# A change to a kernel

A Trainium2 kernel in raw Bass. Each change is traced through the code before it is run; then its result is given, and at the end why.

## The inputs

From the reference program:

~~~python
D_MODEL = 1024
BATCH = 1
SEQ = 1024
DEPTH = 1
DEC_BATCH = 1
DEC_SEQ = 64
PAST_LEN = 2048
CHUNK = 64
Q_BLOCK = 128
A_HEADS = 8
NOPE_DIM = 64
ROPE_DIM = 32
V_DIM = 64
Q_LORA = 384
KV_LORA = 256
ROPE_THETA = 10000.0
SM_SCALE = (NOPE_DIM + ROPE_DIM) ** -0.5
R_HEADS = 8
R_HEAD_DIM = 64
R_WIDTH = R_HEADS * R_HEAD_DIM
DECAY_LORA = 64
AAA_LORA = 64
GATE_LORA = 128
RW_COLS = 3 * R_WIDTH + DECAY_LORA + AAA_LORA + GATE_LORA
MLA_COLS = Q_LORA + KV_LORA + ROPE_DIM
IN_COLS = MLA_COLS + RW_COLS
D_MIX = A_HEADS * V_DIM + R_WIDTH
D_FF = -(-8 * D_MODEL // (3 * 256)) * 256
RMS_EPS = 1e-6
LNX_EPS = 64e-5
kernel_name = 'hybrid_mla_rwkv7_stream_step'
~~~

The reference program's inputs, by name, type and shape:

~~~text
x_prompt: float32 [1, 1024, 1024]
x_sample: float32 [1, 64, 1024]
c_prompt: float32 [1, 1024]
c_sample: float32 [1, 1024]
cache_ckv: float32 [1, 1, 2048, 256]
cache_krope: float32 [1, 1, 2048, 32]
state_wkv: float32 [1, 1, 8, 64, 64]
state_shift: float32 [1, 1, 1792]
ada_w: float32 [1, 1024, 6144]
ada_b: float32 [1, 6144]
norm_g: float32 [1, 4, 1024]
w_in: float32 [1, 1024, 2464]
q_norm_g: float32 [1, 384]
kv_norm_g: float32 [1, 256]
w_uq: float32 [1, 384, 768]
w_uk: float32 [1, 256, 8, 64]
w_uv: float32 [1, 256, 8, 64]
rw_mu: float32 [1, 1792]
rw_w0: float32 [1, 512]
rw_w2: float32 [1, 64, 512]
rw_a0: float32 [1, 512]
rw_a2: float32 [1, 64, 512]
rw_g2: float32 [1, 128, 512]
rw_kk: float32 [1, 512]
rw_ka: float32 [1, 512]
rw_rk: float32 [1, 8, 64]
lnx_g: float32 [1, 512]
lnx_b: float32 [1, 512]
w_out: float32 [1, 1024, 1024]
w_gate: float32 [1, 1024, 2816]
w_up: float32 [1, 1024, 2816]
w_down: float32 [1, 2816, 1024]
~~~

## The kernel

This version passes the check below. Parts that the changes do not touch are left out, as marked.

~~~python
import itertools
from contextlib import ExitStack, contextmanager
import numpy as np
import concourse.bass as bass
from concourse import mybir
F32 = mybir.dt.float32
F32R = mybir.dt.float32r
ALU = mybir.AluOpType
ACT = mybir.ActivationFunctionType
AX_X = mybir.AxisListType.X
P = 128
D = 1024
KD = D // P
TP = 1024
TS = 64
T = TP + TS
PAST = 2048
C = 64
HEADS = 8
PAIRS = HEADS // 2
# ... lines 21 to 23 left out
KQ, KKV = QL // P, KVL // P
RW = 512
KR = RW // P
# ... lines 27 to 30 left out
TM = T + 1
SAMPLE_COL = TP + 1
# ... lines 33 to 38 left out
LEVELS = 6
SF = 6
CHUNKS = TP // C
# ... lines 42 to 48 left out
K_CHUNKS = CH + [(T + 512 * j, 512) for j in range(PAST // 512)]
V_GROUPS = [[0, 1, 2, 3], [4, 5, 6, 7], [8]] + [list(range(9 + 4 * j, 13 + 4 * j)) for j in range(4)]
PROMPT_JOBS = list(reversed(range(TP // C)))
SAMPLE_JOB, SAMPLE_PARTS, SAMPLE_AT = TP // C, 4, 6
SKEYS = TS + PAST
SPART = SKEYS // SAMPLE_PARTS
JOB_ORDER = PROMPT_JOBS[:SAMPLE_AT] + [SAMPLE_JOB] + PROMPT_JOBS[SAMPLE_AT:]
JOBS = len(JOB_ORDER)
def job_groups(job):
    n, most = (job // 2 + 1, 4) if job < SAMPLE_JOB else (1 + PAST // P, 3)
    parts = -(-n // most)
    return [(n * i // parts, n * (i + 1) // parts) for i in range(parts)]
TURNS = [(job, t0, t1) for job in JOB_ORDER for t0, t1 in job_groups(job)]
T_END = {job: i + 1 for i, (job, _, _) in enumerate(TURNS)}
SCORES = [(job, 0) for job in PROMPT_JOBS[:2]]
# ... lines 64 to 71 stand in the diff
assert all(sorted(x) == list(range(min(x), max(x) + 1)) for x in OUT_BLOCKS)
def pair_units(first, last):
    units = [("keys", l, 0) for l in range(len(K_CHUNKS)) if first]
    units += [("query", l, 0) for l in range(2 * len(CH))] + [("value", g, 0) for g in range(len(V_GROUPS))]
    next_keys = [("keys", l, 1) for l in range(len(K_CHUNKS)) if not last]
    scored, out, before = 0, None, None
    blocks = OUT_BLOCKS
    def scores(count):
        nonlocal scored
        new = range(scored, min(scored + count, N_SCORES))
        scored += len(new)
        units.extend(("scores", x, 0) for x in new)
# ... lines 84 to 90 stand in the diff
            units.append(("turn", x, 0))
            if out is not None:
# ... lines 93 to 100 stand in the diff
            if before is not None:
                units.append(("values", before, 0))
                if TURNS[before][0] != job and any(TURNS[before][0] == x[-1] for x in blocks):
                    out = TURNS[before][0]
            before = x
    return units + [("values", before, 0), ("out", JOB_ORDER[-1], 0)] + next_keys
FIRST_UNITS, MID_UNITS, LAST_UNITS = pair_units(True, False), pair_units(False, False), pair_units(False, True)
def unit_counts(units):
    return [int(kind not in ("exp", "norm", "out")) for kind, _, _ in units]
SLOTS = TP // C + 2
SLOT_UNITS, LAST_SLOT_UNITS = 2 + 1 + 2 * (LEVELS - 1), 4
EARLY, LATE = 4, 32
LATE_SPLITS = [3] * 4 + [2] * 10
WB = 6
class Steps:
    def __init__(self, eng, sem):
        self.eng, self.sem, self.base, self.n = eng, sem, 0, 0
# ... lines 118 to 122 left out
    def done(self, ins):
        self.mark(ins)
        self.wait()
    @contextmanager
    def loop(self, count, per):
        start = self.base + self.n
        count = count if isinstance(count, range) else range(count)
        with self.eng.Fori(count[0], count[-1] + 1) as i:
            self.base, self.n = (i * per + (start - count[0] * per) if per else start), 0
            yield i
            assert self.n == per, f"the body makes {self.n} steps, not {per}"
        self.base, self.n = start + len(count) * per, 0
def build(nc, d):
    with ExitStack() as ctx:
        def sem(name):
            return ctx.enter_context(nc.semaphore(name))
        def place(start, *tensors):
            out = []
            for name, shape, *dt in tensors:
                out.append(nc.alloc_sbuf_tensor_at(name, shape, dt[0] if dt else F32, offset=start))
                start += -(-int(np.prod(shape[1:])) * 4 // 32) * 32
            return *out, start
        (con, vec, mod, gains, cs_c, omm, oma, sh_out, sm, krope, rstd, WA) = place(
# ... lines 146 to 149 left out
            ("sh_out", [P, 14, 2]), ("sm", [P, 32]),
            ("krope", [P, T]), ("rstd", [P, T]))
        tile = [P, KD, P]
        wraw0, wraw1, whi0, whi1, wlo0, wlo1, R1 = place(
            WA, ("wraw0", tile), ("wraw1", tile), ("whi0", tile, F32R), ("whi1", tile, F32R), ("wlo0", tile, F32R), ("wlo1", tile, F32R))
        wraw, whi, wlo = [wraw0, wraw1], [whi0, whi1], [wlo0, wlo1]
        hhi, hlo, R2 = place(R1, ("hhi", [P, KD, T], F32R), ("hlo", [P, KD, T], F32R))
        END = nc.sbuf_usable_end
        sq = [P, 4, 364]
        x1, s0, s1, r0, r1, end = place(R2, ("x1", [P, KD, T]), ("sq1_0", sq), ("sq1_1", sq), ("mrow0", [P, P]), ("mrow1", [P, P]))
        sq1, mrow = [s0, s1], [r0, r1]
        assert end <= END
        *slab, end = place(R1, *((f"slab{u}", [P, KD, 512]) for u in range(EARLY)))
        assert end <= R2
        cq, ckv, raw0, raw1, mix, end = place(R2, ("cq", [P, KQ, T]), ("ckv", [P, KKV, T]), ("raw0", [P, TM + 1]), ("raw1", [P, TM + 1]),
                                              ("mix", [P, RW_TILES, TM]))
        raw = [raw0, raw1]
        assert end <= END
        cr0, l0, l1, ends = place(-(-(end - 5 * TM * 4) // 32) * 32, ("cond0", [P, D]), ("late0", [P, D]), ("late1", [P, D]))
        assert ends <= end - 2 * TM * 4
        cr1, end = place(end, ("cond1", [P, D]))
        assert end <= END
        cond, late = [cr0, cr1], [l0, l1]
        RAW_AT = R2 + (KQ + KKV) * T * 4
        MIX_AT = RAW_AT + 2 * (-(-(TM + 1) * 4 // 32) * 32)
        lw, kk, bb, sqr, rn, w2a2, g2, end = place(R1, ("lw", [P, KR, TM]), ("kk", [P, KR, TM]), ("bb", [P, KR, TM]), ("sqr", [P, TM]),
                                                   ("rn", [P, TM]), ("w2a2", [P, RW]), ("g2", [P, RW]))
        assert end <= R2
        sl0, sl1, end = place(WA, ("sq_lat0", sq), ("sq_lat1", sq))
        sq_lat = [sl0, sl1]
        bn0, bn1, go0, go1, tmp, end = place(WA, ("bn0", [P, TM]), ("bn1", [P, TM]), ("go0", [P, TM]), ("go1", [P, TM]), ("tmp", [P, TM]))
        bonus, gout = [bn0, bn1], [go0, go1]
        assert end <= R1
        cum, pinc0, pneg, bk, ar0, vv, gm0, tt0, xt, bktm0, uv, st0, st1, rhs, end = place(
            WA, ("cum", [P, PAIRS, C + 1]), ("pinc0", [P, PAIRS, C + 1]), ("pneg", [P, PAIRS, C]), ("bk", [P, PAIRS, 2 * C]),
            ("ar0", [P, PAIRS, 2 * C]), ("vv", [P, PAIRS, 2, C]), ("gm0", [P, 2, PAIRS, 2 * C]),
            ("tt0", [P, 2, PAIRS, C]),
            ("xt", [P, PAIRS, C]), ("bktm0", [P, PAIRS, P]), ("uv", [P, PAIRS, P]), ("st0", [P, PAIRS, DH]), ("st1", [P, PAIRS, DH]),
            ("rhs", [P, PAIRS, C]))
        state = [st0, st1]
        assert end <= R1
        gm1, end = place(WA - T * 4, ("gm1", [P, 2, PAIRS, 2 * C]))
        assert end <= WA
        nlev, tt1, end = place(RAW_AT, ("nlev", [P, LEVELS, PAIRS, C]), ("tt1", [P, 2, PAIRS, C]))
        assert end <= MIX_AT
        past, kt0, kt1, qt0, qt1, vt, aw, pinc1, end = place(
            R1, ("past", [P, KKV, PAST]), ("kt0", [P, KEYS]), ("kt1", [P, KEYS]), ("qt0", [P, T]), ("qt1", [P, T]), ("vt", [P, 25, P]), ("aw", [P, 1280]),
# ... lines 197 to 206 stand in the diff
        assert end <= OATT_AT
        oatt, _ = place(OATT_AT, ("oatt", [P, PAIRS, T]))
        yt, _ = place(R2, ("yt", [P, KR, T]))
        bon, gat, end = place(MIX_AT, ("bon", [P, KR, T]), ("gat", [P, KR, T]))
        assert end <= OATT_AT
        yn, ysq0, ysq1, end = place(R1, ("yn", [P, KR, T]), ("ysq0", [P, T]), ("ysq1", [P, T]))
        ysq = [ysq0, ysq1]
        assert end <= R2
        m1, x2, s0, s1, end = place(R2, ("m1", [P, KD, T]), ("x2", [P, KD, T]), ("sq2_0", sq), ("sq2_1", sq))
        sq2 = [s0, s1]
        assert end <= END
        acc, ahi, alo, draw, dhi0, dhi1, dlo0, dlo1, sil0, sil1, sil2, end = place(
            R2, ("acc", [P, KD, T]), ("ahi", [P, 4, T], F32R), ("alo", [P, 4, T], F32R), ("draw", [P, D]),
# ... lines 220 to 222 left out
        assert end <= END
        x3, _ = place(R1, ("x3", [P, KD, T]))
        s0, s1, end = place(R1 + KD * T * 4, ("sq3_0", sq), ("sq3_1", sq))
        assert end <= R2
        sq3 = [s0, s1]
        ps = ctx.enter_context(nc.psum_tensor("ps", [P, 8, 512], F32))
        ident = con[:, K_IDENT:K_IDENT + P]
        ones = con[:, K_ONES:K_ONES + P]
        block64 = con[:, K_BLOCK:K_BLOCK + P]
        gmask = con[:, K_GMASK:K_GMASK + P]
        eye2 = con[:, K_EYE2:K_EYE2 + C]
# ... lines 234 to 266 left out
        c_cum, c_exp_a, c_exp, c_ab, c_k, c_v = sem("c_cum"), sem("c_exp_a"), sem("c_exp"), sem("c_ab"), sem("c_k"), sem("c_v")
        c_gmm, c_tr, c_gm, c_tm, c_lev = sem("c_gmm"), sem("c_tr"), sem("c_gm"), sem("c_tm"), sem("c_lev")
        c_xmm, c_xev, c_tmm, c_tev = sem("c_xmm"), sem("c_xev"), sem("c_tmm"), sem("c_tev")
        c_rmm, c_rev, c_umm, c_uev, c_ymm, c_yev, c_smm, c_sev = (sem(n) for n in (
            "c_rmm", "c_rev", "c_umm", "c_uev", "c_ymm", "c_yev", "c_smm", "c_sev"))
        c_uvv = sem("c_uvv")
        state_out = sem("state_out")
        mean_mm, yc_done, ysq_done, var_mm, y_root, y_norm, y_affine = (sem(n) for n in (
            "mean_mm", "yc_done", "ysq_done", "var_mm", "y_root", "y_norm", "y_affine"))
        rw_done = sem("rw_done")
        qkv_norm = sem("qkv_norm")
        past_in, aw_in = sem("past_in"), sem("aw_in")
        krope_put = sem("krope_put")
# ... lines 280 to 286 stand in the diff
        x2_in, x2_done, x2_out = sem("x2_in"), sem("x2_done"), sem("x2_out")
        acc_zero = sem("acc_zero")
        d_in, d_hi, d_lo, down_ready = sem("d_loaded"), sem("d_hi"), sem("d_lo"), sem("down_ready")
        d_added = sem("down_added")
        sil_ready, act_hi, act_lo, prod_ready = sem("silu_ready"), sem("act_hi"), sem("act_lo"), sem("product_ready")
        krope_copied = sem("krope_copied")
        x3_in, scaled, y_done, stored = sem("x3_in"), sem("scaled"), sem("y_done"), sem("stored")
        def start_at_one(eng, *sems):
            for x in sems:
                eng.sem_inc(x, 1)
        OUT_M = (MLA_TILES + RW_TILES) // 2
        FF_M = OUT_M + KD // 2
        END_M = FF_M + 2 * GROUPS
        def segments(c):
            a, n = CH[c]
            b = a + n
            return [(a, n, 0)] if b <= TP else [(a, TP - a, 0), (TP, b - TP, 1)]
        def o_parts(h):
            return [(h[:, 0:KR, :], oatt[:, :, :]), (h[:, KR:KD, :], yt[:, :, :])]
# ... lines 306 to 331 left out
        for r, (name, (k, _)) in enumerate(NORMS.items()):
# ... lines 333 to 345 left out
        def norm_sum(pe, name, sqbuf, c):
# ... lines 347 to 352 left out
            for j in range(per):
                piece = first_piece[name] + c * per + j
                pe.wait_ge(sq_ready, piece + 1)
                for i in range(4 * j, min(4 * j + 4, k)):
                    mm = nc.tensor.matmul(ps[:, 6 + q % 2, 0:n], ones, sqbuf[piece % 2][:, i - 4 * j, 0:n], start=(i == 0), stop=(i == k - 1))
# ... lines 358 to 368 left out
        def norm_recip(dve, name, c):
# ... lines 370 to 372 left out
            nc.vector.reciprocal(rstd[:, a:a + n], rstd[:, a:a + n]).then_inc(rstd_ready, 1)
            dve.wait_ge(rstd_ready, q + 1)
        def probs_of(job):
            return spr if job == SAMPLE_JOB else probs[PROMPT_JOBS.index(job) % 2]
        def tile_rows(job, t):
            if job == SAMPLE_JOB:
                return 8 + t, TS + P * (t - 1) if t else 0, P if t else TS
            return t, P * t, min(P, C * (job + 1) - P * t)
        def score_pieces(x):
            job, part = SCORES[x]
            at, n, step_n = (TP + SPART * part, SPART, SPART // 2) if job == SAMPLE_JOB else (0, C * (job + 1), 512)
            return [(b, at + s, min(step_n, n - s)) for b, s in enumerate(range(0, n, step_n))]
        def score_cols(x):
            job, _ = SCORES[x]
            banks = ps[:, 2 * (x % 2):2 * (x % 2) + 2, :]
            return banks[:, :, 0:SPART // 2] if job == SAMPLE_JOB else banks.rearrange("p a b -> p (a b)")[:, 0:C * (job + 1)]
        NMAX, SUM, RECIP, S_NMAX, S_SUM, S_SCALE, S_ALL, S_TOTAL, S_RECIP = 0, 2, 4, 8, 12, 16, 20, 21, 22
        def at_least(eng, signal, value):
            if not isinstance(value, int) or value > 0:
                eng.wait_ge(signal, value)
# ... lines 393 to 398 left out
        def interleave(one, costs, other, steps_other):
            done, work = 0, 0
            for cost in costs:
                next(one)
                work += cost
                while done * sum(costs) < work * steps_other:
                    next(other)
                    done += 1
# ... lines 407 to 410 left out
        def _(sp):
# ... lines 412 to 449 left out
            def spill(field, j, row):
                sp.dma_start(d["scan"][0:CHUNKS, :, field, j, :].rearrange("c p t -> p c t"),
                             row[:, 0:TP].rearrange("p (c t) -> p c t", t=C)).then_inc(scan_out, 16)
                sp.dma_start(d["scan"][CHUNKS, :, field, j, :], row[:, SAMPLE_COL:TM]).then_inc(scan_out, 16)
            def spill_row(name, j, row, signal):
                sp.dma_start(d[name][j, :, 0:TP], row[:, 0:TP]).then_inc(signal, 16)
                sp.dma_start(d[name][j, :, TP:T], row[:, SAMPLE_COL:TM]).then_inc(signal, 16)
# ... lines 457 to 515 left out
            sp.wait_ge(o_ev, len(OUT_BLOCKS) * PAIRS + 1)
# ... lines 517 to 527 left out
            for c, (a, n) in enumerate(CH):
# ... lines 529 to 534 left out
            for c, (a, n) in enumerate(CH):
# ... lines 536 to 538 left out
            def load_down(g, u, first=False):
                if not first:
                    sp.wait_ge(d_lo, 2 * g + u)
                sp.dma_start(draw[:, :], d["w_down"][bass.ds((2 * g + u) * P, P), :]).then_inc(d_in, 16)
# ... lines 543 to 563 left out
            for c, (a, n) in enumerate(CH):
# ... lines 565 to 571 left out
        def _(pool):
# ... lines 573 to 587 left out
            def prepare(f, u):
# ... lines 589 to 591 left out
                for e in range(2):
                    r = slice(64 * e, 64 * e + 64)
                    k_half = bk[r, :, C * (1 - e):C * (1 - e) + C]
                    nc.gpsimd.tensor_tensor(k_half, cin[u][r, 4, :, :], pneg[r, :, :], ALU.mult).then_inc(c_k, 1)
            def slot_pool(s, u):
                if not isinstance(s, int) or s <= CHUNKS:
                    pool.wait_ge(c_gm, 2 * s + 2 + 1)
                    pool.wait_ge(c_xmm, LEVELS * s + 1)
                    for l in range(LEVELS):
                        for e in range(2):
                            r = slice(64 * e, 64 * e + 64)
                            lv = con[r, K_LEVEL + C * l:K_LEVEL + C * l + C].unsqueeze(1).broadcast_to([64, PAIRS, C])
                            nc.gpsimd.tensor_tensor(nlev[r, l, :, :], gm[u][r, e, :, 0:C], lv, ALU.mult).then_inc(c_lev, 1)
# ... lines 605 to 623 left out
        def _(act):
# ... lines 625 to 677 left out
            def put_chunks(u, m, place):
                for c in range(3):
                    act.wait_ge(out_ready[u], 3 * m + c + 1)
                    parts = place(c)
                    for j, (dst, a, n) in enumerate(parts):
                        ins = nc.scalar.copy(dst, ps[:, 3 * u + c, a:a + n])
# ... lines 684 to 701 left out
            def raw_place(u):
                def place(c):
                    a, n = CH[c]
                    if c < 2:
                        return [(raw[u][:, 1 + a:1 + a + n], 0, n)]
                    return [(raw[u][:, 1 + a:1 + TP], 0, TP - a), (raw[u][:, TM + 1 - TS:TM + 1], TP - a, TS)]
                return place
            def raw_rows(m, j, u, first=False):
                if not first:
                    act.wait_ge(mix_done, j - 1)
                step.mark(nc.scalar.copy(raw[u][:, TP + 1:TP + 2], vec[:, bass.ds(j + V_SHIFT, 1)]))
# ... lines 713 to 715 left out
                step.mark(nc.scalar.copy(sh_out[:, bass.ds(j, 1), :].rearrange("p a b -> p (a b)"), raw[u][:, TP:TM + 1:TM - TP]))
                nc.scalar.mul(mix[:, bass.ds(j, 1), :].rearrange("p a b -> p (a b)"), raw[u][:, 0:TM],
                              vec[:, bass.ds(j + V_MU, 1)]).then_inc(raw_ready, 1)
# ... lines 719 to 723 left out
            with step.loop(3, 6) as i:
# ... lines 725 to 744 left out
            for j in range(KR):
                for s, (dst, vcol) in enumerate(((lw, V_W0), (bb, V_A0))):
                    act.wait_ge(lora_mm, 2 * j + s + 1)
                    nc.scalar.activation(dst[:, j, :].rearrange("p (c n) -> p c n", c=3), ps[:, 3 * s:3 * s + 3, 0:CM], ACT.Sigmoid,
# ... lines 749 to 769 left out
            def prepare_scalar(f, u):
                act.wait_ge(c_cum, f + 1)
                act.wait_ge(c_k, 2 * f + 1)
                at_least(act, c_ab, f)
                at_least(act, c_sev, f)
# ... lines 775 to 796 left out
            def slot_scalar(s, u):
# ... lines 798 to 809 left out
                at_least(act, c_smm, s)
# ... lines 811 to 837 left out
            def attend_scalar(hp, units):
                for kind, x, ahead in units:
                    if kind == "keys":
# ... lines 841 to 850 left out
            def put_keys(l, hp):
                dst, n = K_CHUNKS[l]
                act.wait_ge(kp_mm, 7 * hp + l + 1)
                nc.scalar.copy(kt[0][0:64, dst:dst + n], ps[0:64, l % 4, 0:n]).then_inc(ka_ev, 1)
# ... lines 855 to 859 left out
                tiles = V_GROUPS[g]
                act.wait_ge(vp_mm, 7 * hp + g + 1)
                rows = TS if tiles == [8] else P
                nc.scalar.copy(vt[0:rows, tiles[0]:tiles[-1] + 1, :],
                               ps[0:rows, (7 + g) % 4, 0:P * len(tiles)].rearrange("p (a b) -> p a b", b=P)).then_inc(v_ev, 1)
            def exponentials(x, hp):
                job, part = SCORES[x]
                act.wait_ge(nmax, N_SCORES * hp + x + 1)
                if job == SAMPLE_JOB:
                    act.wait_ge(t_mm, N_TURNS * hp + 1)
                    dst, at = spr[:, SPART * part:SPART * part + SPART].rearrange("p (a b) -> p a b", a=2), part
                    stats = (S_NMAX + part, S_SUM + part)
                else:
# ... lines 873 to 878 stand in the diff
                if job == SAMPLE_JOB and part == SAMPLE_PARTS - 1:
                    act.wait_ge(smp_max, hp + 1)
                    nc.scalar.activation(sm[:, S_SCALE:S_SCALE + SAMPLE_PARTS], sm[:, S_NMAX:S_NMAX + SAMPLE_PARTS], ACT.Exp,
                                         bias=sm[:, S_ALL:S_ALL + 1], scale=-1.0).then_inc(smp_scale, 1)
            def put_probs(x, hp):
                _, t0, t1 = TURNS[x]
                at_least(act, o_mm, N_TURNS * hp + x - RING + 1 + 1)
                act.wait_ge(t_mm, N_TURNS * hp + x + 1 + 1)
                nc.scalar.copy(pt[:, x % RING, 0:P * (t1 - t0)], ps[:, 4, 0:P * (t1 - t0)]).then_inc(t_ev, 1)
            prepare_scalar(0, 0)
            interleave(attend_scalar(0, FIRST_UNITS), unit_counts(FIRST_UNITS), slots(slot_scalar, FIRST_SLOTS), slot_units(FIRST_SLOTS))
            with step.loop(range(1, PAIRS - 1), 4 * 3) as hp:
                interleave(attend_scalar(hp, MID_UNITS), unit_counts(MID_UNITS), slots(slot_scalar, MID_SLOTS, 4 * hp), slot_units(MID_SLOTS))
# ... lines 892 to 900 left out
            for j in range(KR):
                act.wait_ge(var_mm, j + 1)
                for c, (a, n) in enumerate(CH):
# ... lines 904 to 915 left out
            act.wait_ge(o_ev, len(OUT_BLOCKS) * PAIRS + 1)
            act.wait_ge(rw_done, KR)
            for dst, src in o_parts(hhi):
                nc.scalar.copy(dst, src).then_inc(osplit_hi, 1)
# ... lines 920 to 939 left out
            def gate(g, slot, j, first=False, last=False):
                m = 2 * g + FF_M + j
                q = 6 * g + 3 * j
                for c, (a, n) in enumerate(CH):
# ... lines 944 to 951 left out
                for c, (a, n) in enumerate(CH):
# ... lines 953 to 971 left out
            for c, (a, n) in enumerate(CH):
# ... lines 973 to 979 left out
                for i, (k, b, w, s) in enumerate(parts):
# ... lines 981 to 987 left out
        def _(dve):
            step = Steps(dve, v_step)
            start_at_one(dve, c_gm, c_sev, o_ev, qd_ev, d_added)
            dve.wait_ge(vec_in, 16)
            dve.wait_ge(const_in, 16)
            step.mark(nc.vector.tensor_scalar(omm[:, :], vec[:, V_MU:V_MU + 14], -1.0, 1.0, ALU.mult, ALU.add))
            step.mark(nc.vector.tensor_scalar(oma[:, :], vec[:, V_KA:V_KA + 4], -1.0, 1.0, ALU.mult, ALU.add))
            def times_rstd(dst, src, c):
                a, n = CH[c]
                nc.vector.tensor_tensor(dst[:, :, a:a + n], src[:, :, a:a + n], over_tiles(rstd[:, a:a + n], KD), ALU.mult).then_inc(xn_ready, 1)
# ... lines 998 to 1001 left out
            def affine_half(src, c, gain, shift, count):
                for k in range(KD // 2, KD):
                    for b, w, s in segments(c):
                        ins = nc.vector.tensor_scalar(src[:, k, b:b + w], src[:, k, b:b + w], gains[:, gain, k, s:s + 1], mod[:, shift + k, s:s + 1],
                                                      ALU.mult, ALU.add)
# ... lines 1007 to 1013 left out
            def gain(which, at0, plus, last=False):
                g = vec[:, V_NORM + 8 * which:V_NORM + 8 * which + 8].unsqueeze(2).broadcast_to([P, 8, 2])
                ins = nc.vector.scalar_tensor_tensor(out=gains[:, which, :, :], in0=mod[:, at0:at0 + 8, :], scalar=plus, in1=g,
                                                     op0=ALU.add, op1=ALU.mult)
# ... lines 1018 to 1032 left out
            def late_modulation(count):
                for t in itertools.islice(late_tiles, count):
                    dve.wait_ge(late_in[t % 2], 16 * (t // 2 + 1))
                    for s in range(2):
                        if t or s:
                            dve.wait_ge(late_step, 2 * t + s)
                        nc.vector.scalar_tensor_tensor(out=ps[:, 6:8, :].rearrange("p a b -> p (a b)"), in0=late[t % 2][:, :], scalar=1.0, in1=cond[s][:, :],
                                                       op0=ALU.mult, op1=ALU.mult, accum_out=mod[:, 4 * EARLY + t, s:s + 1]).then_inc(late_step, 1)
            for n in range(MLA_TILES):
# ... lines 1042 to 1044 left out
                if n == MLA_TILES - 1:
                    dve.wait_ge(bank_free[u], 3 * m + 3)
                    step.mark(nc.vector.tensor_tensor(krope[64:96, :], mix[64:96, 12, 0:T], cs[64:96, :], ALU.mult))
                    step.done(nc.vector.tensor_tensor(mix[64:96, 13, 0:T], mix[96:128, 12, 0:T], cs[96:128, :], ALU.mult))
                    nc.vector.tensor_tensor(krope[64:96, :], krope[64:96, :], mix[64:96, 13, 0:T], ALU.add).then_inc(krope_put, 1)
                    dve.wait_ge(krope_put, 1)
            def shift_mix(j, u):
                dve.wait_ge(raw_ready, j + 1)
                m2 = mix[:, bass.ds(j, 1), :].rearrange("p a b -> p (a b)")
                nc.vector.scalar_tensor_tensor(out=m2, in0=raw[u][:, 1:TM + 1], scalar=omm[:, bass.ds(j, 1)], in1=m2,
                                               op0=ALU.mult, op1=ALU.add).then_inc(mix_done, 1)
# ... lines 1056 to 1076 left out
            for name, src, k, v0 in (("q", cq, KQ, V_QG), ("kv", ckv, KKV, V_KVG)):
                for c, (a, n) in enumerate(CH):
                    norm_recip(dve, name, c)
                    dve.wait_ge(sq_used, first_piece[name] + c + 1)
                    for t in range(k):
                        ins = nc.vector.scalar_tensor_tensor(out=src[:, t, a:a + n], in0=src[:, t, a:a + n], scalar=vec[:, v0 + t:v0 + t + 1],
                                                             in1=rstd[:, a:a + n], op0=ALU.mult, op1=ALU.mult)
# ... lines 1084 to 1091 left out
            for j in range(KR):
                nc.vector.tensor_scalar(kk[:, j, :], mix[:, KR + j, :], vec[:, V_KK + j:V_KK + j + 1], None, ALU.mult).then_inc(kk_raw, 1)
                dve.wait_ge(lora_ev, 2 * j + 2)
                dve.wait_ge(kk_raw, j + 1)
                step.done(nc.vector.tensor_scalar(tmp[:, :], bb[:, j, :], vec[:, V_KA + j:V_KA + j + 1], oma[:, j:j + 1], ALU.mult, ALU.add))
                step.done(nc.vector.tensor_tensor(mix[:, KR + j, :], mix[:, KR + j, :], tmp[:, :], ALU.mult))
# ... lines 1098 to 1100 left out
                nc.vector.scalar_tensor_tensor(out=bonus[j % 2][:, :], in0=mix[:, j, :], scalar=vec[:, V_RK + j:V_RK + j + 1], in1=mix[:, KR + j, :],
                                               op0=ALU.mult, op1=ALU.mult).then_inc(bonus_raw, 1)
                dve.wait_ge(kk_root, j + 1)
                step.done(nc.vector.tensor_scalar(rn[:, :], rn[:, :], 1e-12, None, ALU.max))
                step.done(nc.vector.reciprocal(rn[:, :], rn[:, :]))
                dve.wait_ge(kk_sq, j + 1)
                step.done(nc.vector.tensor_tensor(kk[:, j, :], kk[:, j, :], rn[:, :], ALU.mult))
                nc.vector.tensor_tensor(bb[:, j, :], bb[:, j, :], kk[:, j, :], ALU.mult).then_inc(pre_done, 1)
                dve.wait_ge(bonus_mm, j + 1)
                nc.vector.tensor_tensor(thirds(bonus[j % 2][:, :]), ps[:, 3:6, 0:CM], thirds(mix[:, 2 * KR + j, :]), ALU.mult).then_inc(bonus_done, 1)
            def prepare_sums(f, u):
                dve.wait_ge(cin_in[u], 8 * f + 16 - 8 * u)
                dve.wait_ge(c_exp, f + 1)
                for p in range(PAIRS):
                    ins = nc.vector.tensor_tensor_scan(cum[:, p, 1:C + 1], ones[:, 0:C], cin[u][:, 0, p, :], 0.0, ALU.mult, ALU.add)
# ... lines 1116 to 1119 left out
            def prepare_rows(f, u):
# ... lines 1121 to 1123 left out
                at_least(dve, c_ymm, f)
                step.mark(nc.vector.tensor_tensor(a[:, :, 0:C], x[:, 1, :, :], pinc[u][:, :, 0:C], ALU.mult))
                step.mark(nc.vector.tensor_tensor(a[:, :, C:2 * C], x[:, 3, :, :], pinc[u][:, :, 1:C + 1], ALU.mult))
                step.mark(nc.vector.tensor_tensor(bk[0:64, :, 0:C], x[0:64, 2, :, :], pneg[0:64, :, :], ALU.mult))
                nc.vector.tensor_tensor(bk[64:128, :, C:2 * C], x[64:128, 2, :, :], pneg[64:128, :, :], ALU.mult).then_inc(c_ab, 1)
            def causal(j, u):
                dve.wait_ge(c_lev, 2 * LEVELS * j + 1)
                at_least(dve, c_ymm, j)
                for e in range(2):
                    dve.wait_ge(c_gmm, 2 * j + e + 1)
                    nc.vector.tensor_tensor(gm[u][:, e, :, :], ps[:, WB + e, :].rearrange("p (a b) -> p a b", a=PAIRS),
                                            gmask.unsqueeze(1).broadcast_to([P, PAIRS, P]), ALU.mult).then_inc(c_gm, 1)
            def invert_first(j, u):
                eye4 = eye2.unsqueeze(1).broadcast_to([P, PAIRS, C])
                dve.wait_ge(c_lev, 2 * LEVELS * j + 2 + 1)
                at_least(dve, c_umm, j)
# ... lines 1140 to 1149 left out
            def next_state(i, u, last):
# ... lines 1151 to 1153 left out
                step.done(nc.vector.tensor_tensor(st[:, :, :], st[:, :, :], ps[:, WB + 1, 0:PAIRS * DH].rearrange("p (a b) -> p a b", a=PAIRS), ALU.add))
                nc.vector.tensor_tensor(st[:, :, :], st[:, :, :], pinc[u][:, :, C:C + 1].broadcast_to([P, PAIRS, DH]), ALU.mult).then_inc(c_sev, 1)
# ... lines 1156 to 1191 left out
            def job_max(x, hp):
                job, part = SCORES[x]
                dve.wait_ge(s_mm, N_SCORES * hp + x + 1)
                if job == SAMPLE_JOB:
                    nc.vector.tensor_reduce(sm[:, S_NMAX + part:S_NMAX + part + 1], score_cols(x), mybir.AxisListType.XY, ALU.max,
                                            negate=True).then_inc(nmax, 1)
                    if part == SAMPLE_PARTS - 1:
                        dve.wait_ge(nmax, N_SCORES * hp + x + 1)
                        nc.vector.tensor_reduce(sm[:, S_ALL:S_ALL + 1], sm[:, S_NMAX:S_NMAX + SAMPLE_PARTS], AX_X, ALU.min).then_inc(smp_max, 1)
                else:
                    u = PROMPT_JOBS.index(job) % 2
                    nc.vector.tensor_reduce(sm[:, NMAX + u:NMAX + u + 1], score_cols(x), AX_X, ALU.max, negate=True).then_inc(nmax, 1)
            def job_norm(job, hp):
                dve.wait_ge(p_exp, N_SCORES * hp + S_END[job])
                if job == SAMPLE_JOB:
                    scale = sm[:, S_SCALE:S_SCALE + SAMPLE_PARTS]
                    sums = sm[:, S_SUM:S_SUM + SAMPLE_PARTS]
                    dve.wait_ge(smp_scale, hp + 1)
                    step.done(nc.vector.tensor_tensor(sums, sums, scale, ALU.mult))
                    step.done(nc.vector.tensor_reduce(sm[:, S_TOTAL:S_TOTAL + 1], sums, AX_X, ALU.add))
                    step.done(nc.vector.reciprocal(sm[:, S_RECIP:S_RECIP + 1], sm[:, S_TOTAL:S_TOTAL + 1]))
# ... lines 1213 to 1229 stand in the diff
                nc.vector.tensor_copy(kt[1][0:64, dst:dst + n], ps[64:128, l % 4, 0:n]).then_inc(kd_ev, 1)
            def put_query(l, hp):
                e, (a, n) = l // 3, CH[l % 3]
                dve.wait_ge(qp_mm, 6 * hp + l + 1)
                dve.wait_ge(qd_ev, 6 * hp + l + 1)
                step.mark(nc.vector.scalar_tensor_tensor(out=rtmp[0][64:96, 0:n], in0=ps[64:96, 4 + l % 2, 0:n], scalar=SCALE,
                                                         in1=cs[64:96, a:a + n], op0=ALU.mult, op1=ALU.mult))
                step.done(nc.vector.scalar_tensor_tensor(out=rtmp[1][64:96, 0:n], in0=ps[96:128, 4 + l % 2, 0:n], scalar=SCALE,
                                                         in1=cs[96:128, a:a + n], op0=ALU.mult, op1=ALU.mult))
                nc.vector.tensor_tensor(qt[e][64:96, a:a + n], rtmp[0][64:96, 0:n], rtmp[1][64:96, 0:n], ALU.add).then_inc(qd_ev, 1)
            def attend_vector(hp, units):
                for kind, x, ahead in units:
                    if kind == "keys":
                        put_keys(x, hp + ahead)
                    elif kind == "query":
                        put_query(x, hp)
                    elif kind == "scores":
                        job_max(x, hp)
                    elif kind == "norm":
                        job_norm(x, hp)
                    elif kind == "out":
                        put_out(x, hp)
                    yield
            dve.wait_ge(state_ready, 4)
# ... lines 1254 to 1260 stand in the diff
            dve.wait_ge(y_back, 16 * KR)
            for j in range(KR):
                for c, (a, n) in enumerate(CH):
                    dve.wait_ge(mean_mm, 3 * j + c + 1)
                    ins = nc.vector.scalar_tensor_tensor(out=yt[:, j, a:a + n], in0=ps[:, c, 0:n], scalar=-1.0 / DH, in1=yt[:, j, a:a + n],
                                                         op0=ALU.mult, op1=ALU.add)
                    if c < 2:
                        step.mark(ins)
                ins.then_inc(yc_done, 1)
            step.wait()
            dve.wait_ge(yc_done, KR)
            for j in range(KR):
                dve.wait_ge(y_root, j + 1)
                step.done(nc.vector.reciprocal(yn[:, j, :], yn[:, j, :]))
                dve.wait_ge(ysq_done, j + 1)
                nc.vector.tensor_tensor(yt[:, j, :], yt[:, j, :], yn[:, j, :], ALU.mult).then_inc(y_norm, 1)
            dve.wait_ge(bg_back, 32)
            for j in range(KR):
                dve.wait_ge(y_affine, j + 1)
                step.done(nc.vector.tensor_tensor(yt[:, j, :], yt[:, j, :], bon[:, j, :], ALU.add))
                nc.vector.tensor_tensor(yt[:, j, :], yt[:, j, :], gat[:, j, :], ALU.mult).then_inc(rw_done, 1)
            dve.wait_ge(o_ev, len(OUT_BLOCKS) * PAIRS + 1)
            dve.wait_ge(rw_done, KR)
            for i, (dst, src) in enumerate(o_parts(hlo)):
                dve.wait_ge(osplit_hi, i + 1)
                hi = o_parts(hhi)[i][0].bitcast(F32)
                nc.vector.tensor_tensor(dst, src, hi, ALU.subtract).then_inc(osplit_lo, 1)
# ... lines 1288 to 1291 left out
            def residual(dst, src, which, c, signal):
                parts = [(k, b, w, s) for k in range(KD) for b, w, s in segments(c)]
                for i, (k, b, w, s) in enumerate(parts):
                    ins = nc.vector.scalar_tensor_tensor(out=dst[:, k, b:b + w], in0=src[:, k, b:b + w], scalar=gains[:, which, k, s:s + 1],
                                                         in1=dst[:, k, b:b + w], op0=ALU.mult, op1=ALU.add)
# ... lines 1297 to 1301 left out
            for c, (a, n) in enumerate(CH):
                norm_recip(dve, "m", c)
                step.done(nc.vector.tensor_tensor(m1[:, :, a:a + n], m1[:, :, a:a + n], over_tiles(rstd[:, a:a + n], KD), ALU.mult))
# ... lines 1305 to 1321 left out
            def product(g, slot, j, last=False, adding=None):
# ... lines 1323 to 1326 left out
                for c, (a, n) in enumerate(CH):
                    dve.wait_ge(sil_ready, q + c + 1)
                    dve.wait_ge(out_ready[1], 3 * m + c + 1)
                    nc.vector.tensor_tensor(sil[c][:, 0:n], sil[c][:, 0:n], ps[:, 3 + c, 0:n], ALU.mult).then_inc(prod_ready, 1)
# ... lines 1331 to 1367 left out
            def finish(c):
# ... lines 1369 to 1371 left out
                for j in range(2):
                    h = slice(4 * j, 4 * j + 4)
                    step.done(nc.vector.tensor_tensor(acc[:, h, a:a + n], acc[:, h, a:a + n], over_tiles(rstd[:, a:a + n], 4), ALU.mult))
# ... lines 1375 to 1385 left out
        def _(pe):
            def before_small():
                pe.sem_inc(waited, 1)
            start_at_one(pe, c_tr, c_xmm, c_ymm, c_smm, c_tmm, c_umm, t_mm, o_mm, down_ready)
# ... lines 1390 to 1444 left out
            def block_sum(src, b, signal):
                for c in range(3):
                    mm = nc.tensor.matmul(ps[:, b + c, 0:CM], block64, src[:, CM * c:CM * c + CM], start=True, stop=True)
# ... lines 1448 to 1461 left out
            def per_head():
                return [(p, e, slice(64 * e, 64 * e + 64)) for p in range(PAIRS) for e in range(2)]
            def products(j, u):
                pe.wait_ge(c_ab, j + 1)
                pe.wait_ge(c_k, 2 * j + 2 + 1)
                at_least(pe, c_tev, LEVELS * j)
                at_least(pe, c_sev, j)
                at_least(pe, c_yev, j)
                before_small()
                for e in range(2):
                    r = slice(64 * e, 64 * e + 64)
# ... lines 1473 to 1564 left out
            def scores(x, hp):
                job, _ = SCORES[x]
                q0 = TP if job == SAMPLE_JOB else C * job
                if x >= 2:
                    pe.wait_ge(p_exp, N_SCORES * hp + x - 1)
                else:
                    pe.wait_ge(v_ev, 7 * hp + 7)
                    pe.wait_ge(kd_ev, 7 * hp + 7)
                    pe.wait_ge(qa_ev, 6 * hp + 6)
                    pe.wait_ge(qd_ev, 6 * hp + 6 + 1)
                before_small()
                for b, k0, n in score_pieces(x):
                    for e in range(2):
                        mm = nc.tensor.matmul(ps[64 * e:64 * e + 64, 2 * (x % 2) + b, 0:n], qt[e][0:96, q0:q0 + C], kt[e][0:96, k0:k0 + n],
                                              start=True, stop=True)
# ... lines 1580 to 1586 stand in the diff
                    _, k0, rows = tile_rows(job, t)
                    mm = nc.tensor.transpose(ps[0:rows, 4, P * (t - t0):P * (t - t0) + P], probs_of(job)[:, k0:k0 + rows], ident)
                mm.then_inc(t_mm, 1)
            def values(x, hp):
                job, t0, t1 = TURNS[x]
                n = job_groups(job)[-1][1]
                pe.wait_ge(t_ev, N_TURNS * hp + x + 1)
                block, low = OUT_AT[job]
                if t0 == 0 and job == OUT_BLOCKS[block][0]:
                    pe.wait_ge(o_ev, len(OUT_BLOCKS) * hp + block + 1)
                before_small()
                for t in range(t0, t1):
                    at, _, rows = tile_rows(job, t)
                    for e in range(2):
# ... lines 1601 to 1606 stand in the diff
                if l == 0:
                    pe.wait_ge(aw_in, 16 * hp + 16)
                    at_least(pe, p_exp, N_SCORES * hp)
                if l >= 4:
                    pe.wait_ge(ka_ev, 7 * hp + l - 3)
                    pe.wait_ge(kd_ev, 7 * hp + l - 3)
                before_small()
                for k in range(KKV):
                    src = ckv[:, k, dst:dst + n] if l < 3 else past[:, k, dst - T:dst - T + n]
                    for h in range(2):
                        w = 768 + P * k + 64 * h
                        mm = nc.tensor.matmul(ps[64 * h:64 * h + 64, l % 4, 0:n], aw[:, w:w + 64], src, start=(k == 0), stop=(k == KKV - 1))
                mm.then_inc(kp_mm, 1)
            def query(l, hp):
                e, (a, n) = l // 3, CH[l % 3]
                if l == 0:
                    at_least(pe, t_ev, N_TURNS * hp)
                elif l == 1:
                    pe.wait_ge(o_ev, len(OUT_BLOCKS) * hp + 1)
# ... lines 1626 to 1635 left out
            def value(g, hp):
# ... lines 1637 to 1643 left out
                for x, t in enumerate(tiles):
# ... lines 1645 to 1650 left out
            def attend_tensor(hp, units):
                for kind, x, ahead in units:
                    if kind == "keys":
                        keys(x, hp + ahead)
# ... lines 1655 to 1658 left out
                    elif kind == "scores":
                        scores(x, hp)
# ... lines 1661 to 1672 left out
            pe.wait_ge(o_ev, len(OUT_BLOCKS) * PAIRS + 1)
            pe.wait_ge(c_yev, CHUNKS + 1 + 1)
            for j in range(KR):
                for c, (a, n) in enumerate(CH):
                    if j:
                        pe.wait_ge(yc_done, j)
                    nc.tensor.matmul(ps[:, c, 0:n], block64, yt[:, j, a:a + n], start=True, stop=True).then_inc(mean_mm, 1)
            pe.wait_ge(yc_done, KR)
            for j in range(KR):
# ... lines 1682 to 1684 left out
                for c, (a, n) in enumerate(CH):
                    mm = nc.tensor.matmul(ps[:, 3 + c, 0:n], block64, ysq[j % 2][:, a:a + n], start=True, stop=True)
# ... lines 1687 to 1710 left out
            def ff_project(g, j, u):
                m = 2 * g + FF_M + j
                pe.wait_ge(w_lo, 2 * m + u + 1)
                for c, (a, n) in enumerate(CH):
# ... lines 1715 to 1753 left out
def shape_table():
# ... lines 1755 to 1769 left out
    pos = np.concatenate([np.arange(TP), PAST + np.arange(TS)]).astype(np.float32)
# ... lines 1771 to 1775 left out
def kernel(**inputs):
# ... lines 1777 to 1834 left out
    return (c(y[None, :TP]), c(y[None, TP:]), c(ckv[None, None, :TP]), c(krope[None, None, :TP]), c(wkv[None, None, 0]), c(shift[None, None, 0]),
            c(ckv[None, None, TP:]), c(krope[None, None, TP:]), c(wkv[None, None, 1]), c(shift[None, None, 1]))
~~~

## The check

Each version is built for the chip and then run in the instruction-level simulator with its race detector on. The run must end, and the outputs must be finite and agree with the reference within bounds. A version can fail by a data race, a semaphore race, a deadlock, NaN or inf, wrong values, a read of memory that it has not written, or a refusal by the build. The simulator fills memory that was never written with NaN and refuses most reads of bytes that still belong to an earlier tile. The race detector takes semaphore waits and drains, with what follows from them, as order. Queue order serves between TensorE's matmuls and transposes, except in the row-tile case below; on another engine it does not order a compute instruction's write after an earlier compute instruction's read, whatever the distance. It also counts as data races, when nothing orders them, two engines on one PSUM bank and 32-partition quadrant, reads included; two matmuls from different row tiles of one tiling mode into one bank and quadrant; and two Pool instructions in which different Q7 cores both read or both write the same 16 partitions, the cores being counted from each operand's start partition. A wait on an engine's compute instruction covers its earlier compute instructions. Most reads of SBUF or PSUM bytes last written under another tensor's name are refused, padding included.

## Change 1, to the kernel above

~~~diff
--- before.py
+++ after.py
@@ -64,8 +64,8 @@
 for at, next_job in enumerate(PROMPT_JOBS[2:]):
     SCORES += [(next_job, 0)] + [(SAMPLE_JOB, at)] * (at < SAMPLE_PARTS)
 S_END = {job: i + 1 for i, (job, _) in enumerate(SCORES)}
-P_END = {job: i + 1 + (SAMPLE_PARTS - 1) * (i >= SAMPLE_AT) for i, job in enumerate(JOB_ORDER)}
-N_SCORES, N_TURNS, N_NORMS, RING = len(SCORES), len(TURNS), P_END[JOB_ORDER[-1]], 3
+R_END = {job: i + 1 for i, job in enumerate(PROMPT_JOBS)}
+N_SCORES, N_TURNS, N_PROMPT, RING = len(SCORES), len(TURNS), len(PROMPT_JOBS), 3
 assert N_SCORES % 2 == 0 and N_TURNS % RING == 0
 OUT_BLOCKS = [JOB_ORDER[0:3], JOB_ORDER[3:6], [SAMPLE_JOB], JOB_ORDER[7:11], JOB_ORDER[11:15], JOB_ORDER[15:17]]
 OUT_AT = {job: (i, min(block)) for i, block in enumerate(OUT_BLOCKS) for job in block}
@@ -84,7 +84,7 @@
         if not new and next_keys:
             units.append(next_keys.pop(0))
         return [("exp", x, 0) for x in new]
-    units += scores(2) + [("norm", JOB_ORDER[0], 0)]
+    units += scores(2)
     for i, job in enumerate(JOB_ORDER):
         groups = [x for x, turn in enumerate(TURNS) if turn[0] == job]
         for x in groups:
@@ -93,8 +93,10 @@
                 units.append(("out", out, 0))
                 out = None
             if x == groups[0]:
-                if i + 1 < JOBS:
-                    units.append(("norm", JOB_ORDER[i + 1], 0))
+                if job != SAMPLE_JOB:
+                    units.append(("norm", job, 0))
+                if JOB_ORDER[(i + 1) % JOBS] == SAMPLE_JOB:
+                    units.append(("norm", SAMPLE_JOB, 0))
                 exps = [] if job == SAMPLE_JOB else scores(2 if i < SAMPLE_PARTS else 1)
             if x == groups[-1]:
                 units += exps
@@ -197,10 +199,11 @@
             ("pinc1", [P, PAIRS, C + 1]))
         kt, qt = [kt0, kt1], [qt0, qt1]
         assert end <= R2
-        ci0, ci1, yb0, yb1, vz0, vz1, ar1, bktm1, pr0, pr1, spr, pt, rt0, rt1, end = place(
+        ci0, ci1, yb0, yb1, vz0, vz1, ar1, bktm1, pr0, pr1, spr, pt, rt0, rt1, rdiag, rrows, end = place(
             MIX_AT, ("ci0", [P, SF, PAIRS, C]), ("ci1", [P, SF, PAIRS, C]), ("yb0", [P, PAIRS, C]), ("yb1", [P, PAIRS, C]),
             ("vz0", [P, PAIRS, P]), ("vz1", [P, PAIRS, P]), ("ar1", [P, PAIRS, 2 * C]), ("bktm1", [P, PAIRS, P]),
-            ("pr0", [P, TP]), ("pr1", [P, TP]), ("spr", [P, SKEYS]), ("pt", [P, RING, 4 * P]), ("rt0", [P, 364]), ("rt1", [P, 364]))
+            ("pr0", [P, TP]), ("pr1", [P, TP]), ("spr", [P, SKEYS]), ("pt", [P, RING, 4 * P]), ("rt0", [P, 364]), ("rt1", [P, 364]),
+            ("rdiag", [P, 3, C]), ("rrows", [P, 4 * C]))
         pinc, ar, gm, tt, bktm, vz = [pinc0, pinc1], [ar0, ar1], [gm0, gm1], [tt0, tt1], [bktm0, bktm1], [vz0, vz1]
         cin, ybuf, probs, rtmp = [ci0, ci1], [yb0, yb1], [pr0, pr1], [rt0, rt1]
         OATT_AT = (END - PAIRS * T * 4) // 32 * 32
@@ -280,7 +283,8 @@
         ka_ev, kd_ev, kp_mm = sem("k_even_evicted"), sem("k_odd_evicted"), sem("k_mm")
         qp_mm, qa_ev, qd_ev = sem("q_mm"), sem("q_nope_evicted"), sem("q_rope_evicted")
         vp_mm, v_ev = sem("v_mm"), sem("v_evicted")
-        s_mm, nmax, p_exp, p_norm = sem("scores_ready"), sem("negmax_ready"), sem("exp_ready"), sem("probs_ready")
+        s_mm, nmax, p_exp, recip_put = sem("scores_ready"), sem("negmax_ready"), sem("exp_ready"), sem("reciprocals_ready")
+        smp_norm = sem("sample_scaled")
         smp_max, smp_scale = sem("sample_negmax_ready"), sem("sample_scale_ready")
         t_mm, t_ev, o_mm, o_ev = sem("probs_t_ready"), sem("probs_t_evicted"), sem("out_heads_ready"), sem("out_evicted")
         osplit_hi, osplit_lo = sem("osplit_hi"), sem("osplit_lo")
@@ -873,6 +877,7 @@
                     u = PROMPT_JOBS.index(job) % 2
                     before = PROMPT_JOBS.index(job) - 2
                     act.wait_ge(t_mm, N_TURNS * hp + (T_END[PROMPT_JOBS[before]] if before >= 0 else 0) + 1)
+                    at_least(act, recip_put, N_PROMPT * hp + before + 1 if before >= 0 else N_PROMPT * hp)
                     dst, stats = probs[u][:, 0:C * (job + 1)], (NMAX + u, SUM + u)
                 nc.scalar.activation(dst, score_cols(x), ACT.Exp, bias=sm[:, stats[0]:stats[0] + 1],
                                      accum_out=sm[:, stats[1]:stats[1] + 1]).then_inc(p_exp, 1)
@@ -1213,17 +1218,23 @@
                     step.done(nc.vector.tensor_scalar(scale, scale, sm[:, S_RECIP:S_RECIP + 1], None, ALU.mult))
                     for part in range(SAMPLE_PARTS):
                         keys = spr[:, SPART * part:SPART * part + SPART]
-                        nc.vector.tensor_scalar(keys, keys, sm[:, S_SCALE + part:S_SCALE + part + 1], None, ALU.mult).then_inc(p_norm, 1)
+                        nc.vector.tensor_scalar(keys, keys, sm[:, S_SCALE + part:S_SCALE + part + 1], None, ALU.mult).then_inc(smp_norm, 1)
                 else:
-                    u = PROMPT_JOBS.index(job) % 2
-                    recip, keys = sm[:, RECIP + u:RECIP + u + 1], probs[u][:, 0:C * (job + 1)]
-                    step.done(nc.vector.reciprocal(recip, sm[:, SUM + u:SUM + u + 1]))
-                    nc.vector.tensor_scalar(keys, keys, recip, None, ALU.mult).then_inc(p_norm, 1)
+                    i = PROMPT_JOBS.index(job)
+                    recip = sm[:, RECIP + i % 3:RECIP + i % 3 + 1]
+                    step.done(nc.vector.reciprocal(recip, sm[:, SUM + i % 2:SUM + i % 2 + 1]))
+                    at_least(dve, o_mm, N_TURNS * hp + (T_END[PROMPT_JOBS[i - 3]] if i >= 3 else 0) + 1)
+                    nc.vector.tensor_scalar(rdiag[:, i % 3, :], eye2, recip, None, ALU.mult).then_inc(recip_put, 1)
             def put_out(job, hp):
                 block, low = OUT_AT[job]
                 a, n = C * low, C * len(OUT_BLOCKS[block])
                 dve.wait_ge(o_mm, N_TURNS * hp + T_END[job] + 1)
-                nc.vector.tensor_copy(oatt[:, bass.ds(hp, 1), a:a + n].rearrange("p a b -> p (a b)"), ps[:, 5, 0:n]).then_inc(o_ev, 1)
+                dst = oatt[:, bass.ds(hp, 1), a:a + n].rearrange("p a b -> p (a b)")
+                if job == SAMPLE_JOB:
+                    nc.vector.tensor_copy(dst, ps[:, 5, 0:n]).then_inc(o_ev, 1)
+                else:
+                    step.done(nc.vector.tensor_copy(rrows[:, 0:n], ps[:, 5, 256:256 + n]))
+                    nc.vector.tensor_tensor(dst, ps[:, 5, 0:n], rrows[:, 0:n], ALU.mult).then_inc(o_ev, 1)
             def put_keys(l, hp):
                 dst, n = K_CHUNKS[l]
                 dve.wait_ge(kp_mm, 7 * hp + l + 1)
@@ -1254,7 +1265,7 @@
             prepare_sums(0, 0)
             prepare_rows(0, 0)
             interleave(attend_vector(0, FIRST_UNITS), unit_counts(FIRST_UNITS), slots(slot_vector, FIRST_SLOTS), slot_units(FIRST_SLOTS))
-            with step.loop(range(1, PAIRS - 1), 12 + len(PROMPT_JOBS) + 4 + 4 * 8) as hp:
+            with step.loop(range(1, PAIRS - 1), 12 + len(PROMPT_JOBS) + 4 + len(OUT_BLOCKS) - 1 + 4 * 8) as hp:
                 interleave(attend_vector(hp, MID_UNITS), unit_counts(MID_UNITS), slots(slot_vector, MID_SLOTS, 4 * hp), slot_units(MID_SLOTS))
             dve.wait_ge(state_in, 16)
             interleave(attend_vector(PAIRS - 1, LAST_UNITS), unit_counts(LAST_UNITS), slots(slot_vector, LAST_SLOTS), slot_units(LAST_SLOTS))
@@ -1580,7 +1591,10 @@
                 mm.then_inc(s_mm, 1)
             def turn(x, hp):
                 job, t0, t1 = TURNS[x]
-                pe.wait_ge(p_norm, N_NORMS * hp + P_END[job])
+                if job == SAMPLE_JOB:
+                    pe.wait_ge(smp_norm, SAMPLE_PARTS * hp + SAMPLE_PARTS)
+                else:
+                    pe.wait_ge(p_exp, N_SCORES * hp + S_END[job])
                 at_least(pe, t_ev, N_TURNS * hp + x)
                 before_small()
                 for t in range(t0, t1):
@@ -1601,6 +1615,12 @@
                         r = slice(64 * e, 64 * e + 64)
                         mm = nc.tensor.matmul(ps[r, 5, C * (job - low):C * (job - low) + C], vt[0:rows, at, r], pt[0:rows, x % RING, P * (t - t0) + 64 * e:P * (t - t0) + 64 * e + 64],
                                               start=(t == 0), stop=(t == n - 1))
+                if t1 == n and job != SAMPLE_JOB:
+                    pe.wait_ge(recip_put, N_PROMPT * hp + R_END[job])
+                    at = 256 + C * (job - low)
+                    for e in range(2):
+                        r = slice(64 * e, 64 * e + 64)
+                        mm = nc.tensor.matmul(ps[r, 5, at:at + C], ones[r, 0:C], rdiag[r, (R_END[job] - 1) % 3, :], start=True, stop=True)
                 mm.then_inc(o_mm, 1)
             def keys(l, hp):
                 dst, n = K_CHUNKS[l]
~~~

### Trace

1. Hunks in order.
- `P_END` and `N_NORMS` go; `R_END` and `N_PROMPT` = 16 come.
- The "norm" units move: a prompt job's norm is issued at its own first turn, the sample's at the job before it.
- `rdiag` [P,3,C] and `rrows` [P,4C] are added after `rt1`.
- `p_norm` is split into `recip_put` and `smp_norm`.
- `exponentials` gains a wait on `recip_put`.
- `job_norm` writes a diagonal of reciprocals in place of scaling `probs`.
- `put_out` multiplies bank 5 columns 0:n by a copy of columns 256:256+n.
- The step count grows by `len(OUT_BLOCKS) - 1`.
- `turn` waits on `p_exp` or `smp_norm`.
- `values` adds two matmuls into bank 5.

2. Tables by hand. `JOB_ORDER` = 15,14,13,12,11,10,16,9,...,0. `SCORES` has 2+14+4 = 20 entries; `S_END` is 15:1, 14:2, 13:3, 12:5, 11:7, 10:9, 16:10, 9:11, ..., 0:20. Turns are 12 for jobs 15 to 10, 6 for the sample, 4 for jobs 9 and 8, and 8 for jobs 7 to 0, so 30. `T_END` is 15:2, 14:4, 13:6, ..., 10:12, 16:18, 9:20, 8:22, 7:23, ..., 0:30. `R_END` is 15:1, ..., 0:16.

3. Space. `rdiag` takes 768 bytes and `rrows` 1024, so 1792 more. The region becomes 50048 bytes ahead of `OATT_AT`. WA's start rests on left-out lines, so the total cannot be formed; the growth is small.

4. Does the arithmetic hold? Row 64e+q of `probs` is query q of head e. `eye2` scaled by `recip` puts recip(e,q) at row 64e+q, column q. `ones[r, 0:C]` transposed times that gives recip(e,q) in column q on all 64 output partitions r. The numerator has value dims on partitions r and queries in columns, so the product normalises it. The largest block has 4 jobs, so columns 256 to 511 hold the factors without meeting 0:256. `rrows` holds 256 columns. Each job of a block writes its own 64 columns before `put_out`, so nothing unwritten is read.

5. Is `SUM` overwritten before it is read? `exponentials` for prompt index i waits `N_PROMPT * hp + before + 1`, which is i-1: indices 0 to i-2 have passed their reciprocal, and that one is completed by `step.done`. At i = 0 or 1 the wait is 16·hp, the whole previous pair. The SUM columns are protected.

6. The reciprocal columns are 4, 5, 6, clear of `S_NMAX` = 8. Rewriting column i%3 needs the read by norm i-3 finished. Norm i waits for `p_exp` of its job, which waited for `recip_put` through i-2. That covers i-3; at the start of a pair it covers all 16.

7. `rdiag` slot reuse: `at_least(dve, o_mm, N_TURNS * hp + (T_END[PROMPT_JOBS[i - 3]] if i >= 3 else 0) + 1)`. For i=3 (job 12) that is 2+1, with the counter started at 1, so job 15's last turn is complete, including the factor matmuls, since `mm.then_inc(o_mm, 1)` now hangs on the second of them. For i = 15 it is job 3's turn, 27+1. The slot is free each time.

8. Deadlock: norm 12 needs job 15's values, issued two jobs earlier. PE's `recip_put` wait for a job comes at its last values, after its norm was issued at its first turn. ACT's exp of job 13 follows job 15's turns and needs only norm 15. The sample norm comes at job 10's first turn, after exp part 3 was emitted at the end of job 12. PE turns of the sample come after that. No cycle appears.

9. Steps: `put_query` makes 12, prompt norms 16, the sample 4, `put_out` 5 for the non-sample blocks, and 32 for slots. That matches `12 + len(PROMPT_JOBS) + 4 + len(OUT_BLOCKS) - 1 + 4 * 8`. `rrows` is rewritten only after `o_mm` of the next block, whose first values waited on `o_ev`; the old read is complete.

10. Sample spr: `turn` waits for 4·hp+4 of `smp_norm`, one per part. Prompt turns wait `p_exp` at `S_END`, which orders the write of `probs`; rewriting them still waits on `t_mm`.

11. Does the factor matmul disturb an accumulation group? Its `start=True` clears bits of bank 5 on the quadrants written, but it is issued after t = n-1, with the job's group closed. The next job opens with `start=(t == 0)`. Data stays. That passes.

12. Which row tiles write bank 5? The numerator is `vt[0:rows, at, r]` against `pt[0:rows, ...]` into `ps[r, 5, ...]`, always from partition 0. For job 15, t=7: rows = min(128, 1024-896) = 128, a 128-row tile. For job 14, t=7: rows = min(128, 960-896) = 64. So its last two matmuls are K=64, M=64: row tile 0, with outputs on partitions 0:64 and 64:128.

13. The added ones are `nc.tensor.matmul(ps[r, 5, at:at + C], ones[r, 0:C], rdiag[r, ...], start=True, stop=True)`, K=64, M=64. For e=1 both operands start at partition 64, so this is row tile 64, column tile 64. The Trainium skill (TensorE) takes the row from the operands' start partition. Thus job 14 has numerator e=1 at tile (0,64) and factor e=1 at tile (64,64), one tiling mode, both into bank 5, quadrants 2 and 3. The differing columns (64 to 127 against 320 to 383, low being 13) do not separate them: the Trainium skill (PSUM) measures a collision for two row tiles in one bank and quadrant.

14. Does anything order that pair? Between them stand `pe.wait_ge(recip_put, N_PROMPT * hp + R_END[job])` and the e=0 factor matmul. At hp=0 the wait is for 2, raised by DVE after `p_exp` >= 2 and `o_mm` >= 1. Neither follows job 14's last numerator matmul, whose turn raises `o_mm` only on the later factor matmul. `before_small()` only increments `waited` and stands before the t loop. Queue order does not serve across row tiles of one tiling mode in one bank and quadrant. The pair is unordered, and recurs for every even prompt job and every hp.

15. For odd jobs, numerator K=128 is another tiling mode, so that pair is not counted. The sample adds no factor matmul.

16. Weighing: bookkeeping, slots, steps and values close. The unordered pair of row tiles 0 and 64 in bank 5, first at job 14 of the first head pair, is present in the program on every schedule. The forecast is a data race reported there.

Verdict before the run: it fails with a data race (chance of passing: 14 in 100).

### Result

The version failed with a data race.

~~~text
PsumBankConflict: PSUM bank conflict (core 0): PE WRITE(ps) and the earlier PE WRITE(ps) both use PSUM bank 5, partitions 64-95, and nothing orders them: the earlier instruction is PE instruction #2198 and engine PE is only synchronized with PE instructions through #2163. PSUM collision: two Tensor Engine matmuls from different row tiles (stationary operands at SBUF partitions 0 and 64, tiling mode 64x64) write the same PSUM bank quadrant (partitions 64-127 and 64-127) without ordering. The PE array runs different row tiles of one tiling mode concurrently; on trn2 this is NRT error 1004 (PSUM_COLLISION) at 4 or more fp32 columns per matmul and silently wrong sums at 1-2 columns.
Prior Instruction I-7740 :  PE Matmult out=[dt.float32@ps_set+264768:[[4096, 64], [1, 64]]] in=[dt.float32@pt_136_set+448:[[1536, 64], [1, 64]], dt.float32@vt_122_set+960:[[3200, 64], [1, 64]]] start_tensor_calc=False stop_tensor_calc=True tile_size=(64, 64) tile_position=(0, 64) 
Current Instruction I-7743 :  PE Matmult out=[dt.float32@ps_set+265024:[[4096, 64], [1, 64]]] in=[dt.float32@rdiag_139_set+12352:[[192, 64], [1, 64]], dt.float32@con_49_set+131456:[[2052, 64], [1, 64]]] start_tensor_calc=True stop_tensor_calc=True tile_size=(64, 64) tile_position=(64, 64)  update:S[out_heads_ready]++1
~~~

## Trying a fix

Steps 12 to 14 found it: I-7740 is job 14's last numerator matmul at (0, 64), I-7743 the e = 1 factor matmul at (64, 64). Both write bank 5, unordered. The factors need row tile 0 without mixing heads; one matmul with `block64` supplies both.

~~~diff
--- before.py
+++ after.py
@@ -1619,7 +1619,5 @@
                     pe.wait_ge(recip_put, N_PROMPT * hp + R_END[job])
                     at = 256 + C * (job - low)
-                    for e in range(2):
-                        r = slice(64 * e, 64 * e + 64)
-                        mm = nc.tensor.matmul(ps[r, 5, at:at + C], ones[r, 0:C], rdiag[r, (R_END[job] - 1) % 3, :], start=True, stop=True)
+                    mm = nc.tensor.matmul(ps[:, 5, at:at + C], block64, rdiag[:, (R_END[job] - 1) % 3, :], start=True, stop=True)
                 mm.then_inc(o_mm, 1)
             def keys(l, hp):
~~~

With K = 128 and M = 128, the factor matmul starts at partition 0, so it no longer writes bank 5 from row tile 64. The blocks of ones in `block64` sum each head's diagonal separately and yield the same reciprocals. The matmul clears written-bits in all four quadrants, but both heads' groups are closed by then. Waits, increments and space stay as they were. A later fault hidden by this one remains the main risk, and it looks small. Chance of passing: 87 in 100.

The patched version passed the check.

The pass confirms that the pair in bank 5 is gone and that the values agree; the patched version was not run on a chip. The patch cures the fault: it adds no wait, gives up no part of the change, and still yields each head's own reciprocals. The contents of `block64` rest on left-out lines; its use in `block_sum` and the run's agreeing values bear them out. The code shows no second place to mend.

## Why change 1 failed

The deciding rule stands in the check's text and on the Trainium skill's PSUM page: different row tiles of one tiling mode may not write one bank and quadrant unordered, and queue order does not serve there.

Before the change, the printed numerator matmuls into bank 5 all read their operands from partition 0, so they shared row tile 0 and queue order was enough. A chip can be harmed: the PSUM page measures error 1004 at 4 or more fp32 columns, and here there are 64.

The trace in hindsight. Steps 12 to 14 decided it, and they hold.

Step 15 is true of an odd job's own numerator but leaves out a neighbour: job 1's e=1 factor matmul at row tile 64 is followed by job 0's 64-row numerator at row tile 0, likely unordered too (not run). The full-height factor matmul removes that as well.

Step 3 rested on left-out lines for the region's start. The patched version's pass in the simulator settles that the two new tensors fit, and shows no fault that the check sees in the slots, step counts and waits of steps 5 to 10.

To carry over. When a change adds a matmul whose output shares a PSUM bank and quadrant with other matmuls, list the row tile and tiling mode of each neighbour, short last tiles included. Where two of one tiling mode lie in different row tiles, look for a wait that covers the earlier matmul's completion, since queue order and disjoint columns do not help.
